# A change to a kernel

A Trainium2 kernel in Tile. Each change is traced through the code before it is run; then its result is given, and at the end why.

## The inputs

From the reference program:

~~~python
D_MODEL = 1024
BATCH = 1
SEQ = 512
DEPTH = 1
DA_HEADS = 4
DA_QK_DIM = 64
DA_V_DIM = 2 * DA_QK_DIM
SB_HEADS = 8
SB_DIM = 64
DIL_PAIRS = ((128, 1), (512, 4), (2048, 16))
DIL_GROUPS = len(DIL_PAIRS)
DIL_HEADS_PER_GROUP = 4
DIL_HEADS = DIL_GROUPS * DIL_HEADS_PER_GROUP
DIL_DIM = 128
N_BRANCHES = 3
Q_BLOCK = 128
D_FF = 4 * D_MODEL
PLE_DIM = 256
REL_BUCKETS = 32
REL_MAX_DIST = 2048
BIAS_HEADS = DA_HEADS + DIL_HEADS
DEEPNORM_ALPHA = (2 * DEPTH) ** 0.25
DEEPNORM_BETA = (8 * DEPTH) ** -0.25
LN_EPS = 1e-5
RMS_EPS = 1e-5
IN_SIZES = (
    DA_HEADS * 2 * DA_QK_DIM, DA_HEADS * 2 * DA_QK_DIM, DA_HEADS * DA_V_DIM,
    SB_HEADS * SB_DIM, SB_HEADS * SB_DIM, SB_HEADS * SB_DIM,
    DIL_HEADS * DIL_DIM, DIL_HEADS * DIL_DIM, DIL_HEADS * DIL_DIM,
    N_BRANCHES * D_MODEL,
)
VALUE_SLOTS = (2, 5, 8)
IN_COLS = sum(IN_SIZES)
DA_OUT = DA_HEADS * DA_V_DIM
SB_OUT = SB_HEADS * SB_DIM
DIL_OUT = DIL_HEADS_PER_GROUP * DIL_DIM
def setup_inputs(seed: int = 0) -> dict:
    key = jax.random.key(seed)
    ks = jax.random.split(key, 20)
    f32 = jnp.float32
    nrm = lambda k, shape, s: jax.random.normal(k, shape, f32) * s
    col_scale = jnp.concatenate([jnp.full((s,), DEEPNORM_BETA if idx in VALUE_SLOTS else 1.0, f32)
                                 for idx, s in enumerate(IN_SIZES)])
    return {
        "x": nrm(ks[0], (BATCH, SEQ, D_MODEL), 1.0),
        "p": nrm(ks[1], (DEPTH, BATCH, SEQ, PLE_DIM), 1.0),
        "w_in": nrm(ks[2], (DEPTH, D_MODEL, IN_COLS), D_MODEL ** -0.5) * col_scale,
        "da_lambda": nrm(ks[3], (DEPTH, 4, DA_QK_DIM), 0.1),
        "da_norm": 1.0 + nrm(ks[4], (DEPTH, DA_V_DIM), 0.02),
        "w_branch_da": nrm(ks[5], (DEPTH, DA_OUT, D_MODEL), DA_OUT ** -0.5),
        "w_branch_sb": nrm(ks[6], (DEPTH, SB_OUT, D_MODEL), SB_OUT ** -0.5),
        "w_branch_dil": nrm(ks[7], (DEPTH, DIL_OUT, D_MODEL), DIL_OUT ** -0.5),
        "w_out": nrm(ks[8], (DEPTH, D_MODEL, D_MODEL), D_MODEL ** -0.5 * DEEPNORM_BETA),
        "ln1_g": 1.0 + nrm(ks[9], (DEPTH, D_MODEL), 0.02),
        "ln1_b": nrm(ks[10], (DEPTH, D_MODEL), 0.02),
        "w_up": nrm(ks[11], (DEPTH, D_MODEL, D_FF), D_MODEL ** -0.5),
        "w_down": nrm(ks[12], (DEPTH, D_FF, D_MODEL), D_FF ** -0.5 * DEEPNORM_BETA),
        "w_ple_gate": nrm(ks[13], (DEPTH, D_MODEL, D_MODEL), D_MODEL ** -0.5),
        "w_ple": nrm(ks[14], (DEPTH, PLE_DIM, D_MODEL), PLE_DIM ** -0.5 * DEEPNORM_BETA),
        "ln2_g": 1.0 + nrm(ks[15], (DEPTH, D_MODEL), 0.02),
        "ln2_b": nrm(ks[16], (DEPTH, D_MODEL), 0.02),
        "rel_bias": nrm(ks[17], (REL_BUCKETS, BIAS_HEADS), 0.3),
    }
def setup_inputs(seed=0):
    import zlib
    import numpy as np
    out = dict(_drawn_inputs(seed))
    spreads = {}
    factors = {'da_lambda': 8.0,
     'da_norm': 22.946,
     'ln1_g': 2.783,
     'ln1_b': 2.817,
     'ln2_g': 8.232,
     'ln2_b': 8.189,
     'w_branch_dil': 3.966}
    for name, (base, spread) in spreads.items():
        noise = np.random.default_rng([zlib.crc32(name.encode()), seed]).standard_normal(out[name].shape)
        drawn = base * np.exp(spread * noise) if base else spread * noise
        out[name] = __import__('jax').numpy.asarray(drawn.astype(out[name].dtype))
    for name, factor in factors.items():
        out[name] = (out[name] * factor).astype(out[name].dtype)
    return out
~~~

## The kernel

This version passes the check below. Parts that the changes do not touch are left out, as marked.

~~~python
import math
from collections import deque
from contextlib import ExitStack
import numpy as np
import concourse.bass as bass
from concourse import mybir
from concourse.masks import make_identity
F32 = mybir.dt.float32
F32R = mybir.dt.float32r
BF16 = mybir.dt.bfloat16
AF = mybir.ActivationFunctionType
OP = mybir.AluOpType
S = 512
D = 1024
P = 128
FF = 4096
ALPHA = 2.0 ** 0.25
EPS = 1e-5
LAM_INIT = 0.8 - 0.6 * math.exp(0.0)
NEG = -1.0e30
REL_BUCKETS = 32
REL_MAX_DIST = 2048
OFF = {}
# ... lines 24 to 45 left out
def trunk(tc, a, out):
    nc = tc.nc
    es = ExitStack()
    with es:
        big = es.enter_context(tc.tile_pool(name="big", bufs=64))
        ring = es.enter_context(tc.tile_pool(name="ring", bufs=1))
        one = es.enter_context(tc.tile_pool(name="one", bufs=1))
        psum = es.enter_context(tc.tile_pool(name="psum", bufs=1, space=bass.MemoryType.PSUM))
        dram = es.enter_context(tc.tile_pool(name="dram", bufs=1, space=bass.MemoryType.DRAM))
        nc.scalar.preload_act_table_set("natural_log_exp_and_others")
        NSLOT = 43
        uid = [0]
        def nm(s):
            uid[0] += 1
            return f"{s}_{uid[0]}"
        def slot(name, dt=F32):
            return big.tile([P, 512], dt, name=nm(name), tag="s", bufs=NSLOT)
        def small(name, n):
            return one.tile([P, n], F32, name=nm(name), tag=f"sm{n}", bufs=12)
        def mm_bank():
            return psum.tile([P, 512], F32, name=nm("mm"), tag="mm", bufs=2)
        def at_bank():
            return psum.tile([P, 512], F32, name=nm("at"), tag="at", bufs=6)
        def mm3(ps, wh, wl, xh, xl, start, stop):
            nc.tensor.matmul(ps, wh, xh, start=start, stop=False, skip_group_check=True)
            nc.tensor.matmul(ps, wh, xl, start=False, stop=False, skip_group_check=True)
            nc.tensor.matmul(ps, wl, xh, start=False, stop=stop, skip_group_check=True)
        flip = [0]
        def cp(o, i):
            flip[0] ^= 1
            if flip[0]:
                nc.scalar.copy(o, i)
            else:
                nc.vector.tensor_copy(o, i)
        def split_psum(ps, name, scale=1.0):
            h = slot(name + "h", F32R)
            lo = slot(name + "l", F32R)
            nc.scalar.activation(h, ps, AF.Copy, scale=scale)
            nc.vector.scalar_tensor_tensor(lo, ps, scale, h.bitcast(F32), op0=OP.mult, op1=OP.subtract)
            return h, lo
        def sub_hi(o, ps, sc, hi):
            nc.vector.scalar_tensor_tensor(o, ps, sc, hi.bitcast(F32), op0=OP.mult, op1=OP.subtract)
        A, B = slice(0, 64), slice(64, 128)
        def evac_stacked(ps, name, sc):
            ta, tb = slot(name + "a", F32R), slot(name + "b", F32R)
            nc.scalar.activation(ta[A], ps[A], AF.Copy, scale=sc)
            nc.scalar.activation(tb[B], ps[B], AF.Copy, scale=sc)
            sub_hi(ta[B], ps[A], sc, ta[A])
            sub_hi(tb[A], ps[B], sc, tb[B])
            return ta, tb
        def evac_twice(ps, name, sc):
            ta, tb, lo = slot(name + "a", F32R), slot(name + "b", F32R), slot(name + "l", F32R)
            nc.scalar.activation(ta[A], ps[A], AF.Copy, scale=sc)
            nc.scalar.activation(tb[B], ps[B], AF.Copy, scale=sc)
            sub_hi(lo[A], ps[A], sc, ta[A])
            sub_hi(lo[B], ps[B], sc, tb[B])
            nc.vector.tensor_copy(ta[B], ta[A].bitcast(F32))
            nc.vector.tensor_copy(tb[A], tb[B].bitcast(F32))
            return ta, tb, lo
        def mm_pair(ps, st, tw, side, cs, cm, start, stop):
            rs = (A, B)[side]
            nc.tensor.matmul(ps, st[side][:, cs], tw[side][:, cm], start=start, stop=False, skip_group_check=True)
            nc.tensor.matmul(ps, st[side][rs, cs], tw[2][rs, cm], start=False, stop=stop, skip_group_check=True)
        RING, RAW = 8, 3
        chunks = []
        st = {"dma": 0, "split": 0, "freed": 0}
        def chunk(src, w):
            c = {"src": src, "w": w}
            chunks.append(c)
            return c
        def issue_dma():
            c = chunks[st["dma"]]
            r = ring.tile([P, 1024], F32, name=nm("raw"), tag="raw", bufs=RAW)
            c["raw"] = r[:, :c["w"]]
            nc.sync.dma_start(c["raw"], c["src"])
            st["dma"] += 1
        def issue_split():
            c = chunks[st["split"]]
            w = c["w"]
            if c.get("dst") is None:
                h = ring.tile([P, 1024], F32R, name=nm("wh"), tag="wh", bufs=RING)
                lo = ring.tile([P, 1024], F32R, name=nm("wl"), tag="wl", bufs=RING)
                parts = [(h[:, :w], lo[:, :w], 0, w)]
                c["h"], c["l"] = parts[0][:2]
            else:
                parts = c["dst"]
            for h, lo, a0, a1 in parts:
                raw = c["raw"][:, a0:a1]
                nc.scalar.copy(h, raw)
                nc.vector.tensor_sub(lo, raw, h.bitcast(F32))
            st["split"] += 1
        def pump(limit, most=2):
            n = 0
            while n < most and st["split"] < len(chunks) and st["split"] < limit + RING:
                while st["dma"] < len(chunks) and st["dma"] < st["split"] + RAW:
                    issue_dma()
                issue_split()
                n += 1
            while st["dma"] < len(chunks) and st["dma"] < st["split"] + RAW:
                issue_dma()
        items = []
        def item(cs, mm, ev, n=24, need=None):
            items.append({"c": cs, "mm": mm, "ev": ev, "need": need})
        xhT = one.tile([P, 8, 512], F32R, name="xhT", tag="XH", bufs=1)
        xlT = one.tile([P, 8, 512], F32R, name="xlT", tag="XL", bufs=1)
        xh = [xhT[:, k, :] for k in range(8)]
        xl = [xlT[:, k, :] for k in range(8)]
        xt = a["xT"]
        for i in range(4):
            c = chunk(xt[:, 2 * i:2 * i + 2, :].rearrange("p k t -> p (k t)"), 1024)
            c["x"] = i
        T = {}
        V = {}
        gate_raw = {}
        scale = {"da_q": 0.125, "sb_q": 0.125, "dl_q": 128.0 ** -0.5}
        def t_item(nt, name, j):
            c = chunk(a["wt"][nt].rearrange("p k m -> p (k m)"), 1024)
            def mm(ps):
                for k in range(8):
                    s = slice(k * P, k * P + P)
                    mm3(ps, c["h"][:, s], c["l"][:, s], xh[k], xl[k], k == 0, k == 7)
            def ev(ps):
                sc = scale.get(name, 1.0)
                if name in ("sb_k", "da_q"):
                    T[name, j] = evac_stacked(ps, name, sc)
                elif name in ("sb_q", "da_k"):
                    T[name, j] = evac_twice(ps, name, sc)
                elif name == "gate":
                    t = slot("graw")
                    cp(t, ps)
                    gate_raw[j] = t
                else:
                    t = slot(name)
                    if j < 4:
                        o, i = t, ps
                    else:
                        o = t.rearrange("p (c n) -> p c n", c=4)
                        i = ps.rearrange("p (n c) -> p c n", c=4)
                    if name == "dl_q":
                        nc.scalar.activation(o, i, AF.Copy, scale=sc)
                    else:
                        nc.vector.tensor_copy(o, i)
                    T[name, j] = t
            item([c], mm, ev)
        def v_items(nv, name, g):
            cs = [chunk(a["wv"][nv, c].rearrange("p k n -> p (k n)"), 1024) for c in range(4)]
            for tt in range(4):
                def mm(ps, tt=tt):
                    for k in range(8):
                        c = cs[k // 2]
                        s = slice((k % 2) * 512, (k % 2) * 512 + 512)
                        if name == "dl_v" and g > 0:
                            x1, x2 = xh[k][:, tt::4], xl[k][:, tt::4]
                        else:
                            x1, x2 = xh[k][:, tt * P:tt * P + P], xl[k][:, tt * P:tt * P + P]
                        nc.tensor.matmul(ps, x1, c["h"][:, s], start=k == 0, stop=False)
                        nc.tensor.matmul(ps, x1, c["l"][:, s], start=False, stop=False)
                        nc.tensor.matmul(ps, x2, c["h"][:, s], start=False, stop=k == 7)
                def ev(ps, tt=tt):
                    if name == "sb_v":
                        v = [slot(name, F32R).rearrange("p (h two d) -> p h two d", two=2, d=64) for _ in range(2)]
                        pv = ps.rearrange("p (h d) -> p h d", d=64)
                        for i in range(2):
                            hs = slice(4 * i, 4 * i + 4)
                            nc.scalar.copy(v[i][:, :, 0, :], pv[:, hs, :])
                            nc.vector.tensor_sub(v[i][:, :, 1, :], pv[:, hs, :], v[i][:, :, 0, :].bitcast(F32))
# ... lines 212 to 216 left out
                item(cs if tt == 3 else [], mm, ev, need=cs)
        nt = nv = 0
        order = main_order()
        for kind, name, j in order:
            if kind == "T":
                if name == "gate":
                    continue
                t_item(nt, name, j)
                nt += 1
            else:
                v_items(nv, name, j)
                nv += 1
        oT = {}
        oTs = {}
        merged = {}
        sg = {}
        def gate_sig(i, j):
            t = gate_raw.pop(8 * i + j)
            nc.scalar.activation(t, t, AF.Sigmoid)
            sg[i, j] = t
        def branch_items(j):
            c1 = chunk(a["wb1"][j].rearrange("p k m -> p (k m)"), 1024)
            c2 = chunk(a["wb2"][j].rearrange("p k m -> p (k m)"), 512)
            for i in range(3):
                def mm(ps, i=i):
                    c = c2 if i == 2 else c1
                    for k in range(4):
                        s = slice(((i % 2) * 4 + k) * P, ((i % 2) * 4 + k) * P + P)
                        h, lo = oTs[4 * i + k]
                        mm3(ps, c["h"][:, s], c["l"][:, s], h, lo, k == 0, k == 3)
                def ev(ps, i=i):
# ... lines 248 to 251 left out
                        merged[j] = g
                    else:
                        nc.vector.tensor_add(merged[j], merged[j], g)
                    if i == 2:
                        m = merged[j]
                        h = slot("mh", F32R)
                        lo = slot("ml", F32R)
                        nc.scalar.copy(h, m)
                        nc.vector.tensor_sub(lo, m, h.bitcast(F32))
                        merged[j] = (h, lo)
                item([c1, c2] if i == 2 else [], mm, ev, need=[c1, c2])
        first_branch = [None]
        LEAD = 2
        gates = [(j, i) for j in range(8) for i in range(3)]
        for j in range(LEAD):
            for i in range(3):
                t_item(nt, "gate", 8 * i + j)
                nt += 1
        first_branch[0] = len(items)
        for j in range(8):
            branch_items(j)
            if j + LEAD < 8:
                for i in range(3):
                    t_item(nt, "gate", 8 * i + j + LEAD)
                    nt += 1
        x1 = {}
        x1T = {}
        x1Tl = {}
        acc = {}
        lnc = {}
        def ln_consts(g, b):
            for n in (g, b):
                t = [slot(n) for _ in range(2)]
                for h in range(2):
                    src = a[n]
                    nc.gpsimd.dma_start(t[h], bass.AP(tensor=src.tensor, offset=src.offset + 512 * h,
                                                      ap=[[0, P], [1, 512]]))
                lnc[n] = t
        def layer_norm(ts, g, b, fin):
            s6 = one.tile([P, 2, 6], F32, name=nm("bn6"), tag="bn6", bufs=3)
            for h in range(2):
                nc.vector.bn_stats(s6[:, h, :], ts[h])
            mv = small("mv", 2)
            nc.vector.bn_aggr(mv, s6)
            r = small("lr", 2)
            nc.vector.tensor_scalar(r[:, 0:1], mv[:, 1:2], EPS, None, op0=OP.add)
            nc.gpsimd.tensor_tensor(r[:, 0:1], r[:, 0:1], mhalf, OP.pow)
            nc.vector.scalar_tensor_tensor(r[:, 1:2], mv[:, 0:1], -1.0, r[:, 0:1], op0=OP.mult, op1=OP.mult)
            for h in range(2):
                nc.scalar.activation(ts[h], ts[h], AF.Identity, bias=r[:, 1:2], scale=r[:, 0:1])
                nc.vector.tensor_mul(ts[h], ts[h], lnc[g][h])
                nc.vector.tensor_add(ts[h], ts[h], lnc[b][h])
                fin(h, ts[h])
        xn = {}
        def load_xn(tt):
            for h in range(2):
                t = slot("xn")
                nc.gpsimd.dma_start(t, a["xn"][:, tt, 512 * h:512 * h + 512])
                xn[tt, h] = t
        ln1_done = {}
        def wout_items():
            for half in range(2):
                cs = [chunk(a["wo"][half, c].rearrange("p k n -> p (k n)"), 1024) for c in range(4)]
                for tt in range(4):
                    def mm(ps, tt=tt, cs=cs):
                        for k in range(8):
                            c = cs[k // 2]
                            s = slice((k % 2) * 512, (k % 2) * 512 + 512)
                            h, lo = merged[k]
                            q = slice(tt * P, tt * P + P)
                            nc.tensor.matmul(ps, h[:, q], c["h"][:, s], start=k == 0, stop=False)
                            nc.tensor.matmul(ps, h[:, q], c["l"][:, s], start=False, stop=False)
                            nc.tensor.matmul(ps, lo[:, q], c["h"][:, s], start=False, stop=k == 7)
                    def ev(ps, tt=tt, half=half):
                        y = xn.pop((tt, half))
                        nc.vector.scalar_tensor_tensor(y, y, ALPHA, ps, op0=OP.mult, op1=OP.add)
                        x1[tt, half] = y
                        if half:
                            pending.append(ln1_gen(tt))
                    item(cs if tt == 3 else [], mm, ev, need=cs)
        def ln1_gen(tt):
            def fin(h, t):
                pass
            layer_norm([x1[tt, 0], x1[tt, 1]], "ln1_g", "ln1_b", fin)
            yield
            q = slice(tt * P, tt * P + P)
            if not x1T:
                bh = one.tile([P, 8, 512], F32R, name="x1hT", tag="XH", bufs=1)
                bl = one.tile([P, 8, 512], F32R, name="x1lT", tag="XL", bufs=1)
# ... lines 341 to 343 left out
            for h in range(2):
                tp = at_bank()
                for b in range(4):
                    nc.tensor.transpose(tp[:, b * P:b * P + P], x1[tt, h][:, b * P:b * P + P], ident)
                o = x1T["b"][:, 4 * h:4 * h + 4, q]
                t3 = tp.rearrange("p (k t) -> p k t", k=4)
# ... lines 350 to 358 left out
                    def mm(ps, tt=tt, half=half):
                        c = cs[half]
                        for k in range(2):
                            s = slice(k * 512, k * 512 + 512)
                            q = slice(tt * P, tt * P + P)
                            h, lo = pTs[k]
                            nc.tensor.matmul(ps, h[:, q], c["h"][:, s], start=k == 0, stop=False)
                            nc.tensor.matmul(ps, h[:, q], c["l"][:, s], start=False, stop=False)
                            nc.tensor.matmul(ps, lo[:, q], c["h"][:, s], start=False, stop=k == 1)
                    def ev(ps, tt=tt, half=half):
                        t = slot("ple")
                        cp(t, ps)
                        ple[tt, half] = t
                    item([cs[half]] if tt == 3 else [], mm, ev, need=cs)
        def pleg_items():
            for half in range(2):
                cs = [chunk(a["wg"][half, c].rearrange("p k n -> p (k n)"), 1024) for c in range(4)]
                for tt in range(4):
                    def mm(ps, tt=tt, cs=cs):
                        for k in range(8):
                            c = cs[k // 2]
                            s = slice((k % 2) * 512, (k % 2) * 512 + 512)
                            q = slice(tt * P, tt * P + P)
                            nc.tensor.matmul(ps, x1T[k][:, q], c["h"][:, s], start=k == 0, stop=False)
                            nc.tensor.matmul(ps, x1T[k][:, q], c["l"][:, s], start=False, stop=False)
                            nc.tensor.matmul(ps, x1Tl[k][:, q], c["h"][:, s], start=False, stop=k == 7)
                    def ev(ps, tt=tt, half=half):
                        g = slot("sg2")
                        nc.scalar.activation(g, ps, AF.Sigmoid)
                        nc.vector.tensor_mul(g, g, ple.pop((tt, half)))
                        t = x1[tt, half]
                        nc.vector.scalar_tensor_tensor(t, t, ALPHA, g, op0=OP.mult, op1=OP.add)
                        acc[tt, half] = t
                    item(cs if tt == 3 else [], mm, ev, need=cs)
        hid = {}
        NB = 4
        def mlp_items():
            def up(f):
                c = chunk(a["wu"][f].rearrange("p k m -> p (k m)"), 1024)
                def mm(ps):
                    for k in range(8):
                        s = slice(k * P, k * P + P)
                        mm3(ps, c["h"][:, s], c["l"][:, s], x1T[k], x1Tl[k], k == 0, k == 7)
                def ev(ps):
                    t = slot("hid")
                    nc.scalar.activation(t, ps, AF.Relu)
                    nc.vector.tensor_mul(t, t, t)
                    h = slot("hh", F32R)
                    lo = slot("hl", F32R)
                    nc.scalar.copy(h, t)
                    nc.vector.tensor_sub(lo, t, h.bitcast(F32))
                    hid[f] = (h, lo)
                item([c], mm, ev)
            def down(b):
                cs = [chunk(a["wd"][b * NB + f], 1024) for f in range(NB)]
                for tt in range(4):
                    for half in range(2):
                        def mm(ps, tt=tt, half=half):
                            q = slice(tt * P, tt * P + P)
                            s = slice(half * 512, half * 512 + 512)
                            for f in range(NB):
                                h, lo = hid[b * NB + f]
                                c = cs[f]
                                nc.tensor.matmul(ps, h[:, q], c["h"][:, s], start=f == 0, stop=False)
                                nc.tensor.matmul(ps, h[:, q], c["l"][:, s], start=False, stop=False)
                                nc.tensor.matmul(ps, lo[:, q], c["h"][:, s], start=False, stop=f == NB - 1)
                        def ev(ps, tt=tt, half=half):
                            t = acc[tt, half]
                            nc.vector.tensor_add(t, t, ps)
                            if b == FF // P // NB - 1 and half:
                                def fin(h, y):
                                    (nc.sync if h else nc.scalar).dma_start(
                                        out[0, tt * P:tt * P + P, 512 * h:512 * h + 512], y)
                                layer_norm([acc[tt, 0], acc[tt, 1]], "ln2_g", "ln2_b", fin)
                        item(cs if (tt, half) == (3, 1) else [], mm, ev, need=cs)
            nb = FF // P // NB
            for f in range(NB):
                up(f)
            for b in range(nb):
                if b + 1 < nb:
                    for f in range(NB):
                        up((b + 1) * NB + f)
                down(b)
        wout_at = len(items)
        ple_items()
        wout_items()
        pleg_items()
        mlp_items()
        for i in range(4):
            while st["dma"] < min(len(chunks), st["split"] + RAW):
                issue_dma()
            chunks[i]["dst"] = [(xh[2 * i + j], xl[2 * i + j], 512 * j, 512 * j + 512) for j in range(2)]
            issue_split()
        pump(4, 2)
        ident = one.tile([P, P], F32, name="ident")
        make_identity(nc, ident)
        identb = one.tile([P, P], BF16, name="identb")
        nc.vector.tensor_copy(identb, ident)
        mhalf = one.tile([P, 1], F32, name="mhalf")
        nc.vector.memset(mhalf, -0.5)
        ones_f = one.tile([P, P], F32, name="ones_f")
        nc.gpsimd.memset(ones_f, -1.0)
        ones_r = one.tile([P, P], F32R, name="ones_r")
        nc.vector.tensor_copy(ones_r, ones_f)
        tri_f = one.tile([P, P], F32, name="tri_f")
        nc.gpsimd.affine_select(tri_f, ones_f, pattern=[[-1, P]], compare_op=OP.is_ge, fill=0.0,
                                base=0, channel_multiplier=1)
        tri_r = one.tile([P, P], F32R, name="tri_r")
        nc.vector.tensor_copy(tri_r, tri_f)
        mask_f = one.tile([P, 2, P], F32, name="mask_f")
        nc.gpsimd.memset(mask_f, NEG)
        nc.gpsimd.affine_select(mask_f[:, 1, :], mask_f[:, 1, :], pattern=[[-1, P]], compare_op=OP.is_ge,
                                fill=0.0, base=0, channel_multiplier=1)
        mask_b = one.tile([P, 2, P], BF16, name="mask_b")
        nc.vector.tensor_copy(mask_b, mask_f)
        rel = one.tile([33, 16], F32, name="rel")
        nc.vector.memset(rel, NEG)
        nc.gpsimd.dma_start(rel[0:32, :], a["rel"])
        oh = [slot("oh") for _ in range(3)]
        ohd = a["onehot"]
        nc.gpsimd.dma_start(oh[0][:33, :], ohd[:, 0:512])
        nc.gpsimd.dma_start(oh[1][:33, :], ohd[:, 512:1024])
        nc.gpsimd.dma_start(oh[2][:33, :], ohd[:, 1024:1536])
        rv = dram.tile([16, 640], F32, name="rv")
        def rel_vec(cols, segs):
            for src, d0, n in segs:
                ps = at_bank()
                nc.tensor.matmul(ps[0:4, :n], rel[:, cols], src, start=True, stop=True)
                sb = one.tile([4, 512], F32, name=nm("rvs"), tag="rvs", bufs=2)
                nc.scalar.copy(sb[:, :n], ps[0:4, :n])
                nc.gpsimd.dma_start(rv[cols, d0:d0 + n], sb[:, :n])
        rel_vec(slice(0, 4), [(oh[0][:33, :], 0, 512), (oh[1][:33, 0:128], 512, 128)])
        rel_vec(slice(4, 8), [(oh[1][:33, 128:512], 0, 384)])
        rel_vec(slice(8, 12), [(oh[2][:33, 0:256], 0, 256)])
        rel_vec(slice(12, 16), [(oh[2][:33, 256:512], 0, 256)])
        def shifted(h0, n, m):
            outs = []
            per = 512 // m
            for i in range(0, n, per):
                t = slot("sh")
                s = rv[h0 + i:h0 + i + 1, 0:1]
                nc.gpsimd.dma_start(t.rearrange("p (h m) -> p h m", m=m),
                                    bass.AP(tensor=s.tensor, offset=s.offset,
                                            ap=[[1, P], [640, per], [1, m]]))
                f = slot("shf")
                nc.vector.tensor_copy(f.rearrange("p (h m) -> p h m", m=m)[:, :, ::-1],
                                      t.rearrange("p (h m) -> p h m", m=m))
                outs += [f[:, m * e:m * e + m] for e in range(per)]
            return outs
        tab_da = tab_g0 = tab_g1 = tab_g2 = None
        def tables():
            nonlocal tab_da, tab_g0, tab_g1, tab_g2
            tab_da = shifted(0, 4, 512)
            tab_g0 = shifted(4, 4, 256)
            tab_g1 = shifted(8, 4, 128)
            tab_g2 = shifted(12, 4, 128)
        lam = one.tile([P, 1], F32, name="lam")
        lamt = one.tile([P, 4, 64], F32, name="lamt")
        src = a["da_lambda"]
        nc.gpsimd.dma_start(lamt, bass.AP(tensor=src.tensor, offset=src.offset, ap=[[0, P], [64, 4], [1, 64]]))
        lp = one.tile([P, 2], F32, name="lp")
        for i in range(2):
            nc.vector.scalar_tensor_tensor(lamt[:, 2 * i, :], lamt[:, 2 * i, :], 1.0, lamt[:, 2 * i + 1, :],
                                           op0=OP.mult, op1=OP.mult, accum_out=lp[:, i:i + 1])
        nc.scalar.activation(lp, lp, AF.Exp)
        nc.vector.tensor_sub(lam, lp[:, 0:1], lp[:, 1:2])
        nc.vector.tensor_scalar(lam, lam, LAM_INIT, -1.0, op0=OP.add, op1=OP.mult)
        gcol = one.tile([P, 1], F32, name="gcol")
        nc.gpsimd.dma_start(gcol, a["da_norm"])
        nc.vector.tensor_scalar(gcol, gcol, 1.0 - LAM_INIT, None, op0=OP.mult)
        perm = [slot("perm") for _ in range(2)]
        for i in range(2):
            nc.gpsimd.dma_start(perm[i], a["perm"][:, 512 * i:512 * i + 512])
        exf = one.tile([P, 8], F32, name="exf")
        nc.gpsimd.dma_start(exf, a["exf"])
        pTs = {}
        def load_pT():
            for k in range(2):
                t = slot("pT")
                nc.gpsimd.dma_start(t, a["pT"][:, k, :])
                h = slot("pTh", F32R)
                lo = slot("pTl", F32R)
                nc.scalar.copy(h, t)
                nc.vector.tensor_sub(lo, t, h.bitcast(F32))
                pTs[k] = (h, lo)
        def sb_head(hd):
            pr, side = hd // 2, hd % 2
            rs = (A, B)[side]
            while ("sb_q", pr) not in T or ("sb_k", pr) not in T:
                yield
            blk = [(0, 0, 0, 512), (1, 1, 0, 384), (2, 2, 0, 256), (3, 2, 256, 256)]
            bank = [at_bank() for _ in range(3)]
            for kb, bi, c0, n in reversed(blk):
                ps = bank[bi][:, c0:c0 + n]
                mm_pair(ps, T["sb_k", pr], T["sb_q", pr], side, slice(kb * P, kb * P + P), slice(S - n, S),
                        kb != 2, False)
                if kb == 3:
                    nc.tensor.matmul(ps, identb, mask_b.rearrange("p a b -> p (a b)"), start=False, stop=False,
# ... lines 557 to 562 left out
            for bi in (2, 1, 0):
# ... lines 564 to 566 left out
                nc.scalar.activation(e, ps, AF.Abs)
                nc.scalar.activation(e, e, AF.Exp, scale=-1.0)
                nc.scalar.activation(e, e, AF.Ln, bias=1.0)
                nc.vector.scalar_tensor_tensor(e, ps, 0.0, e, op0=OP.max, op1=OP.add)
                h = slot("sph", F32R)[:, :n]
                lo = slot("spl", F32R)[:, :n]
# ... lines 573 to 576 left out
            for kb, bi, c0, n in reversed(blk):
                ps = bank[bi][:, c0:c0 + n]
                for hl in (sph, spl):
                    nc.tensor.matmul(ps, tri_r, hl[bi][:, c0:c0 + n], start=False, stop=False, skip_group_check=True)
                for kb2, bi2, d0, n2 in blk[kb + 1:]:
                    for hl in (sph, spl):
                        nc.tensor.matmul(bank[bi][:, c0 + n - n2:c0 + n], ones_r, hl[bi2][:, d0:d0 + n2],
                                         start=False, stop=False, skip_group_check=True)
            ah, al = {}, {}
# ... lines 586 to 594 left out
            yield
            while ("sb_v", 0, 3) not in V:
                yield
            po = at_bank()
            for kb, bi, c0, n in blk:
                v = V["sb_v", 0, kb][hd // 4][:, hd % 4]
                nc.tensor.matmul(po[:, S - n:S], v.rearrange("p two d -> p (two d)"), ah[bi][:, c0:c0 + n],
                                 start=kb == 0, stop=False, skip_group_check=True)
                nc.tensor.matmul(po[A, S - n:S], v[:, 0, :], al[bi][:, c0:c0 + n], start=False, stop=kb == 3,
                                 skip_group_check=True)
            if 4 + pr not in oT:
                oT[4 + pr] = slot("oT")
            t = slot("ot")
            nc.scalar.copy(t[A], po[B, :])
            nc.vector.tensor_add(oT[4 + pr][rs, :], po[A, :], t[A])
            yield
        da_on = {}
        da_left = {}
        def da_block(hd, qb):
            while ("da_q", hd) not in T or ("da_k", hd) not in T:
                yield
            n = (qb + 1) * P
            nk = max(n, 256)
            lg, ssum, mx = [], small("ss", 2), small("mx", 2)
            for m in range(2):
                ps = at_bank()
                mm_pair(ps[:, :nk], T["da_q", hd], T["da_k", hd], m, slice(qb * P, qb * P + P), slice(0, nk),
                        True, True)
                t = slot("lg")[:, :n]
                nc.vector.tensor_tensor_reduce(out=t, in0=ps[:, :n], in1=tab_da[hd][:, 384 - 128 * qb:512],
                                               scale=1.0, scalar=-3.0e38, op0=OP.add, op1=OP.max,
                                               accum_out=mx[:, m:m + 1])
                lg.append(t)
            nc.vector.tensor_scalar(mx, mx, -1.0, None, op0=OP.mult)
            for m in range(2):
                nc.scalar.activation(lg[m], lg[m], AF.Exp, bias=mx[:, m:m + 1], accum_out=ssum[:, m:m + 1])
            r = small("rr", 2)
            nc.vector.reciprocal(r, ssum)
            nc.vector.tensor_mul(r[:, 1:2], r[:, 1:2], lam)
            nc.vector.tensor_scalar(lg[1], lg[1], r[:, 1:2], None, op0=OP.mult)
            nc.vector.scalar_tensor_tensor(lg[0], lg[0], r[:, 0:1], lg[1], op0=OP.mult, op1=OP.add)
            yield
            tp = at_bank()
            for b in range(qb + 1):
                nc.tensor.transpose(tp[:, b * P:b * P + P], lg[0][:, b * P:b * P + P], ident)
            wT = slot("wT")[:, :n]
            cp(wT, tp[:, :n])
            yield
            while ("da_v", 0, qb) not in V:
                yield
            po = at_bank()
            for kb in range(qb + 1):
                nc.tensor.matmul(po[:, :P], wT[:, kb * P:kb * P + P], V["da_v", 0, kb][:, hd * P:hd * P + P],
                                 start=kb == 0, stop=kb == qb)
            if hd not in da_on:
                da_on[hd] = slot("on")
                da_left[hd] = 4
            scr = one.tile([P, P], F32, name=nm("scr"), tag="scr", bufs=2)
            ss = small("ms", 1)
            nc.scalar.activation(scr, po[:, :P], AF.Square, accum_out=ss)
            nc.vector.tensor_scalar(ss, ss, 1.0 / P, EPS, op0=OP.mult, op1=OP.add)
            nc.gpsimd.tensor_tensor(ss, ss, mhalf, OP.pow)
            nc.vector.tensor_scalar(da_on[hd][:, qb * P:qb * P + P], po[:, :P], ss, None, op0=OP.mult)
            da_left[hd] -= 1
            yield
            if da_left[hd] == 0:
                tp = at_bank()
                for b in range(4):
                    nc.tensor.transpose(tp[:, b * P:b * P + P], da_on[hd][:, b * P:b * P + P], ident)
                oT[hd] = slot("oT")
                nc.scalar.activation(oT[hd], tp, AF.Copy, scale=gcol)
                yield
        def dil_head(hd):
            while any(("dl_q", 4 * g + hd) not in T or ("dl_k", 4 * g + hd) not in T for g in range(3)):
                yield
            q = [T["dl_q", 4 * g + hd] for g in range(3)]
            k = [T["dl_k", 4 * g + hd] for g in range(3)]
            stt = one.tile([P, 2, 8], F32, name=nm("st"), tag="st", bufs=4)
            L0 = [slot("L0"), slot("L0")]
            L12 = [slot("L12"), slot("L12")]
            pos = [(0, 0, P), (0, P, 256), (1, 0, 256), (1, 256, 256)]
            ps0 = [at_bank(), at_bank()]
            for qb, (bi, c0, n) in enumerate(pos):
# ... lines 678 to 680 left out
            for qb, (bi, c0, n) in enumerate(pos):
                nc.vector.tensor_tensor_reduce(out=L0[bi][:, c0:c0 + n], in0=ps0[bi][:, c0:c0 + n],
                                               in1=tab_g0[hd][:, 256 - n:256], scale=1.0, scalar=-3.0e38,
                                               op0=OP.add, op1=OP.max, accum_out=stt[:, 0, 4 + qb:5 + qb])
            nm0 = small("nm", 8)
            nc.vector.tensor_scalar(nm0[:, 4:8], stt[:, 0, 4:8], -1.0, None, op0=OP.mult)
            for qb, (bi, c0, n) in enumerate(pos):
                nc.scalar.activation(L0[bi][:, c0:c0 + n], L0[bi][:, c0:c0 + n], AF.Exp,
                                     bias=nm0[:, 4 + qb:5 + qb], accum_out=stt[:, 1, 4 + qb:5 + qb])
            yield
            ps12 = [at_bank(), at_bank()]
            for g in range(2):
                for c in range(4):
                    s = slice(c * P, c * P + P)
                    nc.tensor.matmul(ps12[g][:, s], q[1 + g][:, s], k[1 + g][:, s], start=True, stop=True,
                                     skip_group_check=True)
            ma = small("ma", 4)
            for c in range(4):
                s = slice(c * P, c * P + P)
                for g in range(2):
                    o = L12[c // 2][:, (c % 2) * 256 + g * P:(c % 2) * 256 + g * P + P]
                    tab = (tab_g1, tab_g2)[g][hd]
                    nc.vector.tensor_tensor_reduce(out=o, in0=ps12[g][:, s], in1=tab, scale=1.0,
                                                   scalar=-3.0e38 if g == 0 else ma[:, c:c + 1], op0=OP.add,
                                                   op1=OP.max,
                                                   accum_out=ma[:, c:c + 1] if g == 0 else stt[:, 0, c:c + 1])
            nc.vector.tensor_scalar(nm0[:, 0:4], stt[:, 0, 0:4], -1.0, None, op0=OP.mult)
            for c in range(4):
                o = L12[c // 2][:, (c % 2) * 256:(c % 2) * 256 + 256]
                nc.scalar.activation(o, o, AF.Exp, bias=nm0[:, c:c + 1], accum_out=stt[:, 1, c:c + 1])
            r0 = one.tile([P, 4, 2, 4], F32, name=nm("r0"), tag="r0", bufs=2)
            nc.vector.tensor_mul(r0, stt[:, :, 4:8].rearrange("p a b -> p b a").unsqueeze(3).to_broadcast([P, 4, 2, 4]),
                                 exf[:, None, None, 0:4].to_broadcast([P, 4, 2, 4]))
            r1 = one.tile([P, 4, 2, 4], F32, name=nm("r1"), tag="r1", bufs=2)
# ... lines 715 to 723 left out
            oth = one.tile([P, 2, 8], F32, name=nm("ot"), tag="ot", bufs=2)
# ... lines 725 to 728 left out
            ex = one.tile([P, 2, 8], F32, name=nm("ex"), tag="ex", bufs=2)
# ... lines 730 to 749 left out
            for half in range(2):
                tp = at_bank()
                lst = [(kb, qb) for kb in (2 * half, 2 * half + 1) for qb in (kb, kb + 1) if qb < 4]
                for i, (kb, qb) in enumerate(lst):
                    nc.tensor.transpose(tp[:, i * P:i * P + P], src0[qb, kb], ident)
                t = slot("pt0")
                cp(t[:, :len(lst) * P], tp[:, :len(lst) * P])
                t0.append(t)
            yield
            t12 = []
            for g in range(2):
                tp = at_bank()
                for c in range(4):
                    nc.tensor.transpose(tp[:, c * P:c * P + P],
                                        L12[c // 2][:, (c % 2) * 256 + g * P:(c % 2) * 256 + g * P + P], ident)
                t = slot("pt12")
                cp(t, tp)
                t12.append(t)
            yield
            while any(("dl_v", g, 3) not in V for g in range(3)):
                yield
            po = at_bank()
            hs = slice(hd * P, hd * P + P)
            for kb in range(4):
                n = 256 if kb < 3 else P
# ... lines 775 to 777 left out
            for g in range(2):
                for c in range(4):
                    nc.tensor.matmul(po[:, c::4], V["dl_v", 1 + g, c][:, hs], t12[g][:, c * P:c * P + P],
                                     start=False, stop=g == 1 and c == 3, skip_group_check=True)
            oTs[8 + hd] = split_psum(po, "oT")
            yield
        pending = []
        waiting = deque()
        for hd in range(8):
            waiting.append((3, sb_head(hd)))
        for hd in range(4):
            waiting.append((3, dil_head(hd)))
        for hd in range(4):
            for qb in range(4):
                waiting.append((2, da_block(hd, qb)))
        active = []
        BANKS = 6
        def step():
            while waiting and sum(w for w, _ in active) + waiting[0][0] <= BANKS:
                active.append(waiting.popleft())
            for e in list(active):
                try:
                    next(e[1])
                except StopIteration:
                    active.remove(e)
            for g in list(pending):
                try:
                    next(g)
                except StopIteration:
                    pending.remove(g)
        def split_out():
            for i in range(8):
                h = slot("oh", F32R)
                lo = slot("ol", F32R)
                nc.scalar.copy(h, oT[i])
                nc.vector.tensor_sub(lo, oT[i], h.bitcast(F32))
                oTs[i] = (h, lo)
        freed = 4
        prev = None
        for n, it in enumerate(items):
            if n == first_branch[0]:
                while active or waiting:
                    step()
                split_out()
            need = it["need"] or it["c"]
            while any("h" not in c for c in need):
                pump(freed, 1)
            if prev is not None:
                prev[0]["ev"](prev[1])
            if n == 6:
                tables()
            if n == wout_at - 4:
                ln_consts("ln1_g", "ln1_b")
                for tt in range(4):
                    load_xn(tt)
                load_pT()
            if n == wout_at + 24:
                ln_consts("ln2_g", "ln2_b")
            step()
            ps = mm_bank()
            it["mm"](ps)
            freed += len(it["c"])
            pump(freed)
            prev = (it, ps)
            if n + 1 < len(items) and n >= wout_at and pending:
                pass
        prev[0]["ev"](prev[1])
def _bucket(d):
    d = np.maximum(np.asarray(d, np.int64), 0)
    me = REL_BUCKETS // 2
    r = np.log(np.maximum(d, 1).astype(np.float32) / np.float32(me)) / np.float32(math.log(REL_MAX_DIST / me))
    large = me + (r * np.float32(REL_BUCKETS - me)).astype(np.int32)
    return np.where(d < me, d, np.minimum(large, REL_BUCKETS - 1))
def _constants():
    oh = np.zeros((33, 1536), np.float32)
    def fill(c0, n, dist, valid):
        b = np.where(valid, _bucket(dist), 32)
        oh[b, c0 + np.arange(n)] = 1.0
    d = np.arange(640) - 127
    fill(0, 640, d, d >= 0)
# ... lines 858 to 873 left out
    exf[i, 4 + i // 32] = 1.0
    return oh, perm.reshape(128, 1024), exf
def _layout(x, p, w_in, da_lambda, da_norm, w_branch_da, w_branch_sb, w_branch_dil, w_out, ln1_g, ln1_b,
            w_up, w_down, w_ple_gate, w_ple, ln2_g, ln2_b, rel_bias):
    c = np.ascontiguousarray
    x2, w_in = x[0], w_in[0]
    tiles, vs = [], []
# ... lines 881 to 888 left out
    def token_major(w):
        k = w.shape[0] // 256
        return c(w.reshape(k, 2, 128, 2, 512).transpose(3, 0, 2, 1, 4))
    def col_tiles(w):
        k, m = w.shape[0] // 128, w.shape[1] // 128
        return c(w.reshape(k, 128, m, 128).transpose(2, 1, 0, 3))
    oh, perm, exf = _constants()
# ... lines 896 to 914 left out
def kernel(**inputs):
# ... lines 916 to 922 left out
    for name, v in laid.items():
        arrays[f"in_{name}_dram"] = v
        args[name] = nc.dram_tensor(f"in_{name}_dram", v.shape, _mybir.dt.from_np(v.dtype),
                                    kind="ExternalInput").ap()
    out = nc.dram_tensor("out_0_dram", (1, S, D), F32, kind="ExternalOutput").ap()
# ... lines 928 to 932 left out
~~~

## The check

Each version is built for the chip and then run in the instruction-level simulator with its race detector on. The run must end, and the outputs must be finite and agree with the reference within bounds. A version can fail by a data race, a semaphore race, a deadlock, NaN or inf, wrong values, a read of memory that it has not written, or a refusal by the build. The simulator fills memory that was never written with NaN and refuses most reads of bytes that still belong to an earlier tile. Tile gives a tile its slot at its first write; tiles of one tag take their slots in the order in which the code first writes them, while other ready work may be reordered; a deadlock over slots is found when the kernel is built.

## Change 1, to the kernel above

~~~diff
--- before.py
+++ after.py
@@ -151,15 +151,21 @@
         xh = [xhT[:, k, :] for k in range(8)]
         xl = [xlT[:, k, :] for k in range(8)]
         xt = a["xT"]
-        for i in range(4):
+        def x_chunk(i):
             c = chunk(xt[:, 2 * i:2 * i + 2, :].rearrange("p k t -> p (k t)"), 1024)
-            c["x"] = i
+            c["dst"] = [(xh[2 * i + j], xl[2 * i + j], 512 * j, 512 * j + 512) for j in range(2)]
+            c["h"] = None
         T = {}
         V = {}
         gate_raw = {}
         scale = {"da_q": 0.125, "sb_q": 0.125, "dl_q": 128.0 ** -0.5}
         def t_item(nt, name, j):
+            if nt == 0:
+                x_chunk(0)
             c = chunk(a["wt"][nt].rearrange("p k m -> p (k m)"), 1024)
+            if nt == 0:
+                for i in range(1, 4):
+                    x_chunk(i)
             def mm(ps):
                 for k in range(8):
                     s = slice(k * P, k * P + P)
@@ -261,7 +267,7 @@
                         merged[j] = (h, lo)
                 item([c1, c2] if i == 2 else [], mm, ev, need=[c1, c2])
         first_branch = [None]
-        LEAD = 2
+        LEAD = 3
         gates = [(j, i) for j in range(8) for i in range(3)]
         for j in range(LEAD):
             for i in range(3):
@@ -293,14 +299,13 @@
                 nc.vector.bn_stats(s6[:, h, :], ts[h])
             mv = small("mv", 2)
             nc.vector.bn_aggr(mv, s6)
-            r = small("lr", 2)
-            nc.vector.tensor_scalar(r[:, 0:1], mv[:, 1:2], EPS, None, op0=OP.add)
-            nc.gpsimd.tensor_tensor(r[:, 0:1], r[:, 0:1], mhalf, OP.pow)
-            nc.vector.scalar_tensor_tensor(r[:, 1:2], mv[:, 0:1], -1.0, r[:, 0:1], op0=OP.mult, op1=OP.mult)
+            r = small("lr", 1)
+            nc.vector.tensor_scalar(r, mv[:, 1:2], EPS, None, op0=OP.add)
+            nc.gpsimd.tensor_tensor(r, r, mhalf, OP.pow)
             for h in range(2):
-                nc.scalar.activation(ts[h], ts[h], AF.Identity, bias=r[:, 1:2], scale=r[:, 0:1])
-                nc.vector.tensor_mul(ts[h], ts[h], lnc[g][h])
-                nc.vector.tensor_add(ts[h], ts[h], lnc[b][h])
+                nc.vector.scalar_tensor_tensor(ts[h], ts[h], mv[:, 0:1], lnc[g][h], op0=OP.subtract, op1=OP.mult)
+            for h in range(2):
+                nc.vector.scalar_tensor_tensor(ts[h], ts[h], r, lnc[b][h], op0=OP.mult, op1=OP.add)
                 fin(h, ts[h])
         xn = {}
         def load_xn(tt):
@@ -444,12 +449,7 @@
         wout_items()
         pleg_items()
         mlp_items()
-        for i in range(4):
-            while st["dma"] < min(len(chunks), st["split"] + RAW):
-                issue_dma()
-            chunks[i]["dst"] = [(xh[2 * i + j], xl[2 * i + j], 512 * j, 512 * j + 512) for j in range(2)]
-            issue_split()
-        pump(4, 2)
+        pump(4, 6)
         ident = one.tile([P, P], F32, name="ident")
         make_identity(nc, ident)
         identb = one.tile([P, P], BF16, name="identb")
@@ -487,10 +487,6 @@
                 sb = one.tile([4, 512], F32, name=nm("rvs"), tag="rvs", bufs=2)
                 nc.scalar.copy(sb[:, :n], ps[0:4, :n])
                 nc.gpsimd.dma_start(rv[cols, d0:d0 + n], sb[:, :n])
-        rel_vec(slice(0, 4), [(oh[0][:33, :], 0, 512), (oh[1][:33, 0:128], 512, 128)])
-        rel_vec(slice(4, 8), [(oh[1][:33, 128:512], 0, 384)])
-        rel_vec(slice(8, 12), [(oh[2][:33, 0:256], 0, 256)])
-        rel_vec(slice(12, 16), [(oh[2][:33, 256:512], 0, 256)])
         def shifted(h0, n, m):
             outs = []
             per = 512 // m
@@ -508,6 +504,10 @@
         tab_da = tab_g0 = tab_g1 = tab_g2 = None
         def tables():
             nonlocal tab_da, tab_g0, tab_g1, tab_g2
+            rel_vec(slice(0, 4), [(oh[0][:33, :], 0, 512), (oh[1][:33, 0:128], 512, 128)])
+            rel_vec(slice(4, 8), [(oh[1][:33, 128:512], 0, 384)])
+            rel_vec(slice(8, 12), [(oh[2][:33, 0:256], 0, 256)])
+            rel_vec(slice(12, 16), [(oh[2][:33, 256:512], 0, 256)])
             tab_da = shifted(0, 4, 512)
             tab_g0 = shifted(4, 4, 256)
             tab_g1 = shifted(8, 4, 128)
@@ -541,6 +541,11 @@
                 nc.scalar.copy(h, t)
                 nc.vector.tensor_sub(lo, t, h.bitcast(F32))
                 pTs[k] = (h, lo)
+        def split_sb(pr):
+            h, lo = slot("oTh", F32R), slot("oTl", F32R)
+            nc.vector.tensor_copy(h, oT[4 + pr])
+            nc.vector.tensor_sub(lo, oT[4 + pr], h.bitcast(F32))
+            oTs[4 + pr] = (h, lo)
         def sb_head(hd):
             pr, side = hd // 2, hd % 2
             rs = (A, B)[side]
@@ -607,6 +612,8 @@
             t = slot("ot")
             nc.scalar.copy(t[A], po[B, :])
             nc.vector.tensor_add(oT[4 + pr][rs, :], po[A, :], t[A])
+            if side:
+                split_sb(pr)
             yield
         da_on = {}
         da_left = {}
@@ -661,8 +668,10 @@
                 tp = at_bank()
                 for b in range(4):
                     nc.tensor.transpose(tp[:, b * P:b * P + P], da_on[hd][:, b * P:b * P + P], ident)
-                oT[hd] = slot("oT")
-                nc.scalar.activation(oT[hd], tp, AF.Copy, scale=gcol)
+                h, lo = slot("oTh", F32R), slot("oTl", F32R)
+                nc.scalar.activation(h, tp, AF.Copy, scale=gcol)
+                nc.vector.scalar_tensor_tensor(lo, tp, gcol, h.bitcast(F32), op0=OP.mult, op1=OP.subtract)
+                oTs[hd] = (h, lo)
                 yield
         def dil_head(hd):
             while any(("dl_q", 4 * g + hd) not in T or ("dl_k", 4 * g + hd) not in T for g in range(3)):
@@ -791,7 +800,7 @@
             for qb in range(4):
                 waiting.append((2, da_block(hd, qb)))
         active = []
-        BANKS = 6
+        BANKS = 8
         def step():
             while waiting and sum(w for w, _ in active) + waiting[0][0] <= BANKS:
                 active.append(waiting.popleft())
@@ -805,32 +814,26 @@
                     next(g)
                 except StopIteration:
                     pending.remove(g)
-        def split_out():
-            for i in range(8):
-                h = slot("oh", F32R)
-                lo = slot("ol", F32R)
-                nc.scalar.copy(h, oT[i])
-                nc.vector.tensor_sub(lo, oT[i], h.bitcast(F32))
-                oTs[i] = (h, lo)
         freed = 4
         prev = None
         for n, it in enumerate(items):
             if n == first_branch[0]:
                 while active or waiting:
                     step()
-                split_out()
             need = it["need"] or it["c"]
             while any("h" not in c for c in need):
                 pump(freed, 1)
             if prev is not None:
                 prev[0]["ev"](prev[1])
+            pump(freed)
             if n == 6:
                 tables()
-            if n == wout_at - 4:
+            if n == wout_at - 24:
+                load_pT()
+            if n == wout_at - 6:
                 ln_consts("ln1_g", "ln1_b")
                 for tt in range(4):
                     load_xn(tt)
-                load_pT()
             if n == wout_at + 24:
                 ln_consts("ln2_g", "ln2_b")
             step()
~~~

### Trace

**Step 1. Inventory, in diff order.**
- x chunks: created inside `t_item` at `nt == 0` with `dst` and `c["h"] = None`. Chunk order becomes x0, w0, x1, x2, x3, w1.
- `LEAD` 2 to 3: nine gate tiles of tag "s" precede the first branch.
- `layer_norm`: two fused vector operations per half; `r` is [P,1], tag sm1.
- Hand-written x splitting is replaced by `pump(4, 6)`.
- `rel_vec` calls move into `tables()` at `n == 6`, using tags "at" and rvs, the DRAM tile rv, and `oh` for longer.
- `split_sb` and the DA tail write `oTs` pairs early (tag "s"); `split_out` is removed.
- `BANKS` 6 to 8.
- One more `pump(freed)` per item.
- `load_pT` moves to `wout_at - 24`, the ln1 loads to `wout_at - 6`.

**Step 2. Chunks.** Is every x part written before item 0? `pump(4, 6)` allows split < 12 and takes six: x0, w0, x1, x2, x3, w1. That writes all eight `xh`/`xl` slices, provided the first order entry is a "T". `main_order` is left out, so that proviso stays open. `"h" in c` is true for x chunks, and no item needs them. Raw tiles: `st["dma"] < st["split"] + RAW` keeps at most three. Ring: at split = 12 with freed = 4, four chunks were x, so eight weight chunks occupy eight slots. The added `pump(freed)` keeps the same limit, and `freed` grows only after `it["mm"](ps)`. The ring count holds.

**Step 3. Gate order.** Does `LEAD = 3` permute `nt`? The creation order is still (j,i) = (0,0),(0,1),(0,2),(1,0) and so on to (7,2), so each `nt` goes with the same gate. Chunks and items are created together, which keeps `freed` in chunk order.

**Step 4. Layer norm.** The first operation gives (x - mean)*g, the second multiplies by r and adds b. This equals the old result. Scalars are [P,1] fp32 in SBUF; `mhalf` is [P,1] and so is `r`. `fin` runs after the second operation on its half.

**Step 5. Early splits.** DA: `h` holds tp*gcol rounded, `lo` is tp*gcol - h, with one PSUM input. For sb, can the odd head finish first? Heads are popped in order and stepped in list order with identical waits, so the even head's half is added earlier, and `if side: split_sb(pr)` reads both written halves. Keys 0..3 and 4..7 match those `split_out` filled; dil fills 8..11. All generators finish before `first_branch`.

**Step 6. BANKS and rel_vec.** Only two weight-3 generators fit in 8, as before. A weight-2 `da_block` joins two weight-3 ones only when all earlier entries have been popped. The printed da and dil code reads each bank before yielding. Could `rel_vec` at item 6 meet six banks held by two sb heads? The yields in sb_head and the order are partly left out, so this is not decided. `rel`, `oh` and rv have their writers in code before the reads.

**Step 7. Tag "s" in the branch phase.** `NSLOT = 43`. Every branch j reads all of `oTs[4 * i + k]`: 12 pairs, 24 slots, live until branch 7's matmuls. Each finished j leaves an mh/ml pair (2) until w_out. Gates hold one slot each; the branch's ev is partly left out, but its printed lines make `g` become `merged[j]` at i = 0 and be added otherwise, and `gate_sig` works in place.

With `LEAD = 3` the groups are B0 G3 B1 G4 B2 G5 B3 G6 B4 G7 B5 B6 B7: 39 items, so `first_branch = wout_at - 39`.
- Start: 24 + 9 = 33.
- B0: two gates go, mh and ml arrive beside m (peak 33), end 32. G3: 35.
- B1: 34. G4: 37. B2: 36.

`wout_at - 24` is position 15, the first item of G5, with B2's last ev just issued. `load_pT` adds two h/lo pairs; the temporaries peak at 41 and leave 40.
- G5: 43.
- B3: one gate released at i = 1, one at i = 2, then mh and ml: peak 43, end 42.
- G6: its first tile takes 43. Its second would be 44, its third 45.

**Step 8. Does exceeding 43 merely delay?** The passing version also over-asks: at `wout_at - 4` it holds 24 + 12 + 1 + 1 + 3 = 41 and requests ln1 and xn tiles on top. There, the remaining branch evs free their mm banks by reading PSUM into gate tiles already held, so B7's matmuls run and release the 24 slots. Nothing in that chain needs a fresh "s" tile first.

**Step 9. The same test for G6.** The ev of a gate is `t = slot("graw")`, `cp(t, ps)`. The second G6 gate's `cp` is both the first write of the 44th tile and the only read that releases its mm bank. `mm_bank` has `bufs=2`. The second and third G6 outputs fill both banks. B4's first matmul needs the next "mm" tile, and this tag is also first-written in code order, so it waits.

Who can release an "s" slot?
- Gates of j = 4 and 5 go only after B4/B5 evacuations, which need an mm bank.
- `oTs` needs the matmuls of B4..B7, likewise.
- mh/ml need w_out matmuls, and pTh/pTl need ple matmuls, later in "mm" order.
- The pending gate of G6 is read by B6.

Every holder leads back to an mm bank, and both banks wait for an "s" slot. The cycle is closed and independent of engine timing.

**Step 10. Cross-check of the count.** Without the pT pairs, the `LEAD = 3` peak is after G7: 24 + 10 + 9 = 43, exactly fitting. The old `LEAD = 2` peak is 24 + 12 + 6 = 42. So the four pT tiles held from position 15 cause the excess, two at G6.

**Step 11. Forecast.** The hidden order of item 6 and the hidden sb yields leave only possible faults. The slot cycle at G6 follows from printed lines, and a slot deadlock is found while the kernel is built, before any value is computed. A deadlock is expected.

Verdict before the run: it deadlocks (chance of passing: 6 in 100).

### Result

The version deadlocked.

~~~text
DeadlockException: Deadlock detected!
Tile graw_1059_5120 (needed by I-5121, InstTensorCopy from kernel.py::79) is waiting for a slot of tag 's' of pool 'big' (bufs=43); all of that tag's slots are held by graw_1001_4784, graw_1006_4817, graw_1028_4925, graw_1033_4958, graw_1038_4991, graw_1054_5087, graw_996_4751, mh_1016_4878, mh_1048_5052, mh_964_4554, mh_990_4716, ml_1017_4879, ml_1049_5053, ml_965_4555, ml_991_4717, oTh_160_744, oTh_235_1087, oTh_304_1408, oTh_373_1729, oTh_502_2472, oTh_514_2536, oTh_592_2989, oTh_671_3375, oTh_761_3725, oTh_844_4060, oTh_913_4333, oTh_952_4489, oTl_161_745, oTl_236_1088, oTl_305_1409, oTl_3 [cut]
Tile mm_1065_5155 (needed by I-5156, InstMatmult from kernel.py::70) is waiting for a slot of tag 'mm' of pool 'psum' (bufs=2); all of that tag's slots are held by mm_1055_5089, mm_1060_5122.
Tile wh_1068_5199 (needed by I-5201, InstTensorCopy from kernel.py::134) is waiting for a slot of tag 'wh' of pool 'ring' (bufs=8); all of that tag's slots are held by wh_1025_4919, wh_1030_4952, wh_1035_4985, wh_1042_5037, wh_1045_5043, wh_1051_5081, wh_1056_5114, wh_1061_5147.
Tile raw_1070_5203 (needed by I-5204, InstDMACopy from kernel.py::120) is waiting for a slot of tag 'raw' of pool 'ring' (bufs=3); all of that tag's slots are held by raw_1053_5085, raw_1058_5118, raw_1063_5151.
If the tiles on a line above must be live at the same time, raise bufs= for their tag or give some of them another tag.
  line 931, in kernel: with _tile.TileContext(nc) as tc:
~~~

## Trying a fix

Steps 7, 9 and 10 found this: graw_1059 is the second G6 gate, mm_1065 is B4's bank. The printed holders are 39; the cut list likely ends with the four pTh/pTl tiles. They must come after the gate peak, hence beside the ln1 loads at `wout_at - 6`.

~~~diff
--- before.py
+++ after.py
@@ -829,10 +829,9 @@
             if n == 6:
                 tables()
-            if n == wout_at - 24:
-                load_pT()
             if n == wout_at - 6:
                 ln_consts("ln1_g", "ln1_b")
                 for tt in range(4):
                     load_xn(tt)
+                load_pT()
             if n == wout_at + 24:
                 ln_consts("ln2_g", "ln2_b")
~~~

Without the pT pairs, G7 peaks at exactly 24 + 10 + 9 = 43, and B5 ends at 42. The loads queue there, but B6 and B7 evacuate into gates already held, so their matmuls can release the 24 `oTs` slots. Afterwards merged, ln1, xn, pT and ple need 16 + 4 + 8 + 4 + 8 = 40. The exact fit, the left-out `main_order` and values never yet computed are the remaining risks; passing is likely. Chance of passing: 87 in 100.

The patched version passed the check.

The run confirms that the rest of the change passes with the pairs loaded at `wout_at - 6`; it had no chip. The patch cures the fault for the check, giving up only most of the earlier load.

"The printed holders are 39" is false: 31 names show, one of them cut; 39 counts all 12 oTl. "They must come after the gate peak" is too strict, since pairs in a tag of their own need not. "Hence beside the ln1 loads" does not follow either: `wout_at - 9` is also past the last gate's `ev`.

## Why change 1 failed

A tile past a tag's limit only waits, unless the release of every holder depends on something that itself waits for that tile. Here the second and third G6 gates keep both mm banks until their copies can write, and every holder's release needs an mm bank. The cycle follows from giving slots at first write in code order, and from gate `ev` lines that copy PSUM into a fresh tile of tag "s". Before the change, `load_pT` came at `wout_at - 4`, when no gate tile was still to be requested.

On a chip. The build stops while the instructions are being ordered, so no program exists and nothing reaches a chip.

The trace in hindsight. The forecast was right. Steps 7 and 9 decided it, and the recount of step 7 holds: 33, 32, 35, 34, 37, 36, then 40 with the pT pairs, 43, 42, 43, 44. Step 10's 43 and 42 also hold by count; the patched version, which keeps `LEAD = 3` and meets the 43, passes.

Step 7 leaned on the printed part of the branch `ev`, whose remainder is left out. Steps 2 and 6 left `main_order` and the yields of `sb_head` open. The patched version keeps those parts of the change and passes the simulator, which gives no verdict on a chip.

To carry over. When a change prefetches more tiles or loads long-lived ones earlier in a shared tag, count the live slots at each later first write. For a tile past the limit, check whether some holder can be released without anything that waits for that tile; a PSUM bank that only the waiting write's instruction would free is one such link.
